# A change to a kernel

A Trainium2 kernel in raw Bass. Each change is traced through the code before it is run; then its result is given, and at the end why.

## The inputs

From the reference program:

~~~python
D_MODEL = 1024
BATCH = 1
SEQ = 256
DEPTH = 1
HEAD_DIM = 64
N_NSA_HEADS = 8
N_NSA_KV = 2
NSA_REP = N_NSA_HEADS // N_NSA_KV
N_FOX_HEADS = 4
N_SB_HEADS = 4
D_NSA = N_NSA_HEADS * HEAD_DIM
D_FOX = N_FOX_HEADS * HEAD_DIM
D_SB = N_SB_HEADS * HEAD_DIM
D_MIX = D_NSA + D_FOX + D_SB
N_NSA_BRANCH = 3
CMP_LEN = 32
CMP_STRIDE = 16
CMP_HIDDEN = 128
SEL_LEN = 64
SEL_TOPK = 16
WINDOW = 512
Q_BLOCK = 128
N_EXPERTS = 32
TOP_K = 4
D_EXPERT = D_MODEL
SWIGLU_LIMIT = 7.0
SWIGLU_ALPHA = 1.702
MOE_BLOCK = 256
DEEPNORM_ALPHA = (2 * DEPTH) ** 0.25
DEEPNORM_BETA = (8 * DEPTH) ** -0.25
LN_EPS = 1e-5
RMS_EPS = 1e-6
NEG_INF = -1e30
FORGET_BIAS_INIT = 3.0
COL_NSA_Q = D_NSA
COL_NSA_KV = N_NSA_BRANCH * 2 * N_NSA_KV * HEAD_DIM
COL_NSA_GATE = N_NSA_BRANCH * N_NSA_HEADS
COL_FOX_QKV = 3 * D_FOX
COL_FOX_F = N_FOX_HEADS
COL_SB_QKV = 3 * D_SB
OFF_NSA_KV = COL_NSA_Q
OFF_NSA_GATE = OFF_NSA_KV + COL_NSA_KV
OFF_FOX_QKV = OFF_NSA_GATE + COL_NSA_GATE
F32 = jnp.float32
~~~

The reference program's inputs, by name, type and shape:

~~~text
x: float32 [1, 256, 1024]
w_in: float32 [1, 1024, 2844]
b_in: float32 [1, 2844]
cmp_pos_k: float32 [1, 32, 64]
cmp_pos_v: float32 [1, 32, 64]
cmp_w1_k: float32 [1, 2048, 128]
cmp_w2_k: float32 [1, 128, 64]
cmp_w1_v: float32 [1, 2048, 128]
cmp_w2_v: float32 [1, 128, 64]
g_out: float32 [1, 1024]
w_out: float32 [1, 1024, 1024]
ln1_g: float32 [1, 1024]
ln1_b: float32 [1, 1024]
router_w: float32 [1, 1024, 32]
router_b: float32 [1, 32]
w_gate_up: float32 [1, 32, 1024, 2048]
b_gate_up: float32 [1, 32, 2048]
w_down: float32 [1, 32, 1024, 1024]
b_down: float32 [1, 32, 1024]
ln2_g: float32 [1, 1024]
ln2_b: float32 [1, 1024]
~~~

## The kernel

This version passes the check below. Parts that the changes do not touch are left out, as marked.

~~~python
from contextlib import ExitStack
import concourse.bass as bass
from concourse import mybir
ALU = mybir.AluOpType
ACT = mybir.ActivationFunctionType
AX = mybir.AxisListType
F32 = mybir.dt.float32
BF16 = mybir.dt.bfloat16
U32 = mybir.dt.uint32
I32 = mybir.dt.int32
P = 128
TOKENS = 256
TB = TOKENS // P
D = 1024
KT = D // P
DH = 64
CMP_LEN, CMP_STRIDE, CMP_BLOCKS = 32, 16, 16
N_EXPERTS = 32
TOP_K = 4
PAIRS = N_EXPERTS // 2
IN_ORDER = 3
SLOTS = 64
XSLOTS = 32
MAX_EXTRA = (TOKENS - SLOTS) // XSLOTS
EXPERTS_PADDED = N_EXPERTS + 2
GU_CHUNKS = 4
DN_CHUNKS = 4
assert KT == 2 * GU_CHUNKS == 2 * DN_CHUNKS
ALPHA = 2.0 ** 0.25
SCALE = DH ** -0.5
LN_EPS, RMS_EPS = 1e-5, 1e-6
LIMIT, SWIGLU_ALPHA = 7.0, 1.702
MASKED = -1e30
NOT_ROUTED = -4096.0
N_ROWS, G_OUT_COL = 57, 49
GELU_C = 0.7978845608028654
C_Q, C_KC, C_VC, C_KS, C_VS, C_KW, C_VW, C_GATE = 0, 512, 640, 768, 896, 1024, 1152, 1280
C_FQ, C_FK, C_FV, C_FF, C_BQ, C_BK, C_BV, D_IN = 1304, 1560, 1816, 2072, 2076, 2332, 2588, 2844
V_SEL, V_WIN, V_GATE, V_FOX, V_F, V_SB, V_COLS = 0, 128, 256, 280, 536, 540, 796
W_IN_GROUPS = [(C_KC, C_KS), (C_KS, C_FQ), (0, C_KC), (C_FQ, C_FV), (C_FV, C_BQ), (C_BQ, C_BV), (C_BV, D_IN)]
def slope(head):
    return 2.0 ** (-8.0 * (head + 1) / 8)
def hybrid_layer(nc, x, w_in, b_in, pos_k, pos_v, w1_k, w2_k, w1_v, w2_v, g_out, w_out, ln1_g, ln1_b,
                 router_w, router_b, w_gu, b_gu, w_dn, b_dn, ln2_g, ln2_b, out):
    with ExitStack() as ctx:
        def sb(name, cols, dt=F32):
            return ctx.enter_context(nc.sbuf_tensor(name, [P, cols], dt))
        def sem(name):
            return ctx.enter_context(nc.semaphore(name))
        GU = KT * 2 * D
        WB = sb("WB", 2 * GU + KT * D)
# ... lines 52 to 63 left out
        def w_cols(grp, k, c, n):
            a = W_IN_GROUPS[grp][0]
            return w_in_g[grp][:, k, c - a:c - a + n]
        wo_sb = dn_slot
        def carver(region):
            at = [0]
            def take(cols, **shape):
                a = region[:, at[0]:at[0] + cols]
                at[0] += cols
                if shape:
                    names = " ".join(shape)
                    a = a.rearrange(f"p ({names}) -> p {names}", **shape)
                return a
            return take
        X = sb("X", TB * D)
# ... lines 79 to 100 left out
        ysb = take(1024, n=2, d=512)
# ... lines 102 to 105 left out
        CTx = take(TB * P, b=TB, t=P)
# ... lines 107 to 109 left out
        CT = take(TB * P, b=TB, t=P)
# ... lines 111 to 119 left out
        K = sb("K", 1202)
        take = carver(K[:, :])
        ident = take(P)
# ... lines 123 to 126 left out
        lg = take(TB * N_EXPERTS, b=TB, e=N_EXPERTS)
# ... lines 128 to 140 left out
        before = take(2 * P)
# ... lines 142 to 146 left out
        QUARTER = GU // GU_CHUNKS
# ... lines 148 to 160 left out
        V = take(TB * V_COLS, b=TB, c=V_COLS)
# ... lines 162 to 165 left out
        L = [take(768) for _ in range(3)]
        PT = [take(768) for _ in range(2)]
# ... lines 168 to 173 left out
        VCZ = take(512, h=8, d=DH)
# ... lines 175 to 206 left out
        lt = take(TB * 4, b=TB, h=4)
        ncq = take(TB * 4, b=TB, h=4)
        cmx = take(16)
        csm = take(16)
        ones1 = take(1)
        PB = [ctx.enter_context(nc.psum_tensor(f"PB{i}", [P, 512], F32)) for i in range(8)]
        names = """x_in smalls rows_ld rows_ps bv_ld w1ld wo_ld ln_ld ln2_ld bdn_ld bgu_ld cst zer xt_ps xt_sb proj
        ev_dve ev_act kvp_ok g_in g_exp hid hid_dve hid_act hidt hidt_sb kcv kcv_sb csc cexp_in cexp pc pct
        pct_sb logf lf_act clq clq_sb fb_ps fb_ok tables masks sc ttr exp scaled pts pta ptb pv oscaled
        ssq_acc zs zcp sps zmk spm incl arg aexp ssqm rms_in rms_p op ymix lnstat lnp x1ok x1t x1tsb lgt
        route ract rsum cntp routed xin ysb_ok ysb_dv clip cur cse xclip xcur wt_ps xa ohs oht ga
        xg_ok guc g_ok sig act at actT dn_used ct ct_sb comb xoh xga xxg xct xctd xgu gu xguc xdnc xgok xsig
        xact xat xactT xyd fout outd v_self a_self p_self lgp lgc foldok nx_ok wts_ok ctxz ysbz ctz xgs xgt""".split()
        s = {n: sem("s_" + n) for n in names}
        s_win = [sem(f"s_win{i}") for i in range(len(W_IN_GROUPS))]
        s_gul = [[sem(f"s_gul{e}{c}") for c in range(GU_CHUNKS)] for e in range(2)]
        s_dnl = [[sem(f"s_dnl{e}{c}") for c in range(DN_CHUNKS)] for e in range(2)]
        block = ctx.enter_context(nc.Block())
        feat = [("kc", C_KC, 0), ("vc", C_VC, 0), ("ks", C_KS, 1), ("kw", C_KW, 1),
                ("q0", 0, 2), ("q1", 1, 2), ("q2", 2, 2), ("q3", 3, 2),
                ("fq0", C_FQ, 3), ("fq1", C_FQ + P, 3), ("fk0", C_FK, 3), ("fk1", C_FK + P, 3),
                ("bq0", C_BQ, 5), ("bq1", C_BQ + P, 5), ("bk0", C_BK, 5), ("bk1", C_BK + P, 5)]
        toks = {"vs": (C_VS, 128, V_SEL, 1), "vw": (C_VW, 152, V_WIN, 1), "vf": (C_FV, 260, V_FOX, 4),
                "vb": (C_BV, 256, V_SB, 6)}
        early = ["kc", "vc", "ks", "kw", "vw.0", "vw.1", "q0", "q1", "q2", "q3", "vs.0", "vs.1"]
        late = ["fq0", "fq1", "fk0", "fk1", "vf.0", "vf.1", "bq0", "bq1", "bk0", "bk1", "vb.0", "vb.1"]
        outputs = early + late
        NL = len(outputs) - 2
# ... lines 235 to 248 left out
        NU = len(units)
        NSA = 8
# ... lines 251 to 257 left out
        def need(eng, what):
            n, v = ready[what]
            eng.wait_ge(s[n], v)
        def chain(eng, name):
            n = [0]
            def link(ins):
                n[0] += 1
                ins.then_inc(s[name], 1)
                eng.wait_ge(s[name], n[0])
            return link
        @block.sync
        def _(sp_):
# ... lines 270 to 293 left out
            def load_gu(i, par, c):
                kk = KT // GU_CHUNKS
                src = gu_v[2 * i + par] if isinstance(i, int) else gu_v[bass.ds(2 * i + par, 1)].rearrange("e p h m n -> (e p) h m n")
                sp.dma_start(gu_slot[par][:, kk * c:kk * c + kk, :], src[:, c // 2, 2 * (c % 2):2 * (c % 2) + 2, :]).then_inc(s_gul[par][c], 16)
            def load_dn(i, par, c):
                kk = KT // DN_CHUNKS
                src = dn_v[2 * i + par] if isinstance(i, int) else dn_v[bass.ds(2 * i + par, 1)].rearrange("e p h m n -> (e p) h m n")
                sp.dma_start(dn_slot[:, kk * c:kk * c + kk, :], src[:, c // 2, 2 * (c % 2):2 * (c % 2) + 2, :]).then_inc(s_dnl[par][c], 16)
            def count_extra_blocks(e):
                n = sp.value_load(nx[0:1, e:e + 1] if isinstance(e, int) else nx[0:1, bass.ds(e, 1)], min_val=0, max_val=MAX_EXTRA)
                sp.reg_add(xcount, xcount, n)
            def use_by_extra_blocks(c):
                return sp.snap(sp.snap(xcount, min_val=0, max_val=96) * 4 + (c + 1), min_val=1, max_val=4 * 97)
# ... lines 307 to 335 left out
            for c in range(DN_CHUNKS):
                load_dn(0, 0, c)
            sp.wait_ge(s["nx_ok"], 1)
            def next_gu(i, par):
                for c in range(GU_CHUNKS):
                    xc = use_by_extra_blocks(c)
                    sp.wait_ge(s["guc"], i * (2 * GU_CHUNKS) + (par * GU_CHUNKS + c + 1))
                    sp.wait_ge(s["xguc"], xc)
                    load_gu(i + 1, par, c)
            def next_dn(i, par):
                for c in range(DN_CHUNKS):
                    xc = use_by_extra_blocks(c)
                    sp.wait_ge(s["dn_used"], i * (2 * DN_CHUNKS) + (par * DN_CHUNKS + c + 1))
                    sp.wait_ge(s["xdnc"], xc)
                    load_dn(i + par, 1 - par, c)
# ... lines 351 to 366 left out
            for b in range(TB):
                for h in range(2):
                    sp.wait_ge(s["fout"], 2 * b + h + 1)
                    sp.dma_start(out[0, P * b:P * b + P, 512 * h:512 * h + 512], yf[:, b, 512 * h:512 * h + 512])\
                      .then_inc(s["outd"], 16)
            sp.wait_ge(s["outd"], 16 * 2 * TB)
        @block.gpsimd
        def _(pool):
# ... lines 375 to 384 left out
            pool.iota(dist[:, 0:P], [[1, P]], base=0, channel_multiplier=-1,
                      allow_small_or_imprecise_dtypes=True).then_inc(s["tables"], 1)
            pool.iota(dist[:, P:384], [[1, 256]], base=-P, channel_multiplier=-1,
                      allow_small_or_imprecise_dtypes=True).then_inc(s["tables"], 1)
            for t in (bqz, kv2[0], kv2[1]):
                pool.memset(t, 0.0).then_inc(s["zer"], 1)
# ... lines 391 to 396 left out
            pool.iota(iota_s, [[1, SLOTS]], base=0, channel_multiplier=0,
                      allow_small_or_imprecise_dtypes=True).then_inc(s["tables"], 1)
            link(pool.iota(pidx, [[0, SLOTS]], base=0, channel_multiplier=1, allow_small_or_imprecise_dtypes=True))
            pool.tensor_scalar(pidx[32:64, :], pidx[32:64, :], -32.0, None, ALU.add).then_inc(s["tables"], 1)
# ... lines 401 to 409 left out
            pool.iota(dc, [[-P, TB], [CMP_STRIDE, 16]], base=CMP_LEN - 1, channel_multiplier=-1,
                      allow_small_or_imprecise_dtypes=True).then_inc(s["masks"], 1)
            link(pool.memset(vmask, 1.0))
            link(sel_op(out=vmask, in_=vmask, compare_op=ALU.is_ge, fill=0.0, base=0, pattern=[[-16, 8]],
# ... lines 414 to 432 left out
                    pool.wait_ge(s["masks"], 6)
                pool.tensor_tensor(zm[j], zc[j], strict_add, ALU.add).then_inc(s["zmk"], 1)
            for g in range(3):
                pool.wait_ge(s["rms_in"], g + 1)
                pool.tensor_tensor(rms[:, 2 * g:2 * g + 2], rms[:, 2 * g:2 * g + 2], half[:, 0:2], ALU.pow)\
                    .then_inc(s["rms_p"], 1)
            def reciprocal_deviation(n):
                pool.wait_ge(s["lnstat"], n + 1)
                o = 24 + 4 * (n % 2)
                pool.tensor_tensor(st[:, o + 2:o + 3], st[:, o + 1:o + 2], half[:, 0:1], ALU.pow).then_inc(s["lnp"], 1)
            for b in range(TB):
                reciprocal_deviation(b)
            pool.wait_ge(s["x1ok"], 2 * TB)
            pool.memset(ysb, 0.0).then_inc(s["ysbz"], 1)
            for b in range(TB):
                reciprocal_deviation(TB + b)
        @block.scalar
        def _(act):
            link = chain(act, "a_self")
            for dst, src in ((w2sb[:, 0:DH], w2_k[0]), (w2sb[:, DH:2 * DH], w2_v[0]),
                             (rb, router_b[0:1, :].broadcast_to([P, N_EXPERTS]))):
                act.dma_start(dst, src).then_inc(s["smalls"], 16)
            for b in (1, 3):
                act.wait_ge(s["xt_ps"], b + 1)
                act.activation(xT[:, 2 * b:2 * b + 2, :].rearrange("p k t -> p (k t)"), PB[b][:, :], ACT.Copy)\
                   .then_inc(s["xt_sb"], 1)
            act.wait_ge(s["kvp_ok"], 1)
            act.wait_ge(s["zer"], 3)
            def bias_copy(dst, src, name, p0, p1):
                return act.activation(dst, src, ACT.Identity, bias=cols[p0:p1, bcol[name]:bcol[name] + 1])
# ... lines 463 to 485 left out
            def exps(u):
                act.wait_ge(s["ttr"], u + 1)
                l = L[u % 3]
                for c, (a, b) in enumerate(((0, 128), (128, 256), (256, 512), (512, 768))):
                    ins = act.activation(l[:, a:b], l[:, a:b], ACT.Exp, bias=nmx[u % 3][:, c:c + 1],
                                         accum_out=sm[u % 3][:, c:c + 1])
                ins.then_inc(s["exp"], 1)
            def pta(u):
                act.wait_ge(s["pts"], 2 * u + 1)
                if u >= 2:
                    act.wait_ge(s["pv"], u - 1)
                act.activation(PT[u % 2][:, 0:384], PB[4][:, 0:384], ACT.Copy).then_inc(s["pta"], 1)
            def squares(i):
                kind, r = o_order[i]
                last = {"nsa": 2 * r + 2, "fox": 9 + r, "sb": NU + 1 + r}[kind]
                act.wait_ge(s["pv"], last)
                ps = PB[6 + i % 2][:, 0:256]
                g = {"nsa": 0, "fox": 1, "sb": 2}[kind]
                first = r == 0
                if not first:
                    act.wait_ge(s["ssq_acc"], sum(1 for k, rr_ in o_order[:i] if rr_ > 0))
                link(act.activation(ssq[:, g, :] if first else sq, ps, ACT.Square))
                act.activation(oT[:, i, :], ps, ACT.Copy, scale=cols[:, G_OUT_COL + i:G_OUT_COL + i + 1]).then_inc(s["oscaled"], 1)
            for t in range(NSA + 3):
                if t < NSA:
                    exps(t)
                if t == 1:
                    act.wait_ge(s["pct"], 1)
                    act.activation(PcT, PB[5][:, 0:256], ACT.Copy).then_inc(s["pct_sb"], 1)
                if 2 <= t < NSA + 2:
                    pta(t - 2)
# ... lines 517 to 542 left out
                squares(i)
            act.wait_ge(s["op"], 12)
            act.dma_start(bgu[0:N_EXPERTS, :], b_gu[0]).then_inc(s["bgu_ld"], 16)
            act.dma_start(bgu[32:32 + N_EXPERTS, 0:D], b_gu[0][:, D:2 * D]).then_inc(s["bgu_ld"], 16)
            for b in range(TB):
                for h in range(2):
                    act.wait_ge(s["x1t"], 2 * b + h + 1)
                    act.activation(x1T[:, 4 * h:4 * h + 4, P * b:P * b + P],
                                   PB[x1t_bank(b, h)][:, :].rearrange("p (k t) -> p k t", k=4), ACT.Copy)\
                       .then_inc(s["x1tsb"], 1)
                act.wait_ge(s["lgp"], b + 1)
                act.activation(lgT[:, b, :], PB[b][:, 0:P], ACT.Copy).then_inc(s["lgc"], 1)
            act.wait_ge(s["ysbz"], 1)
            act.dma_start(ysb[0:N_EXPERTS, :, :], b_dn[0].rearrange("e (h d) -> e h d", h=2)).then_inc(s["bdn_ld"], 16)
            for b in range(TB):
                act.wait_ge(s["ract"], b + 1)
                act.activation(lg[:, b, :], lg[:, b, :], ACT.Exp).then_inc(s["rsum"], 1)
            def slots_to_sbuf(h, bank, n):
                act.wait_ge(s["ga"], n)
                act.activation(xg[:, 4 * h:4 * h + 4, :].rearrange("p k s -> p (k s)"), PB[bank][:, :], ACT.Copy)\
                   .then_inc(s["xg_ok"], 1)
            slots_to_sbuf(0, 6, 1)
            slots_to_sbuf(1, 7, 2)
            xcount = act.alloc_register("act_extra_blocks")
            act.reg_mov(xcount, 0)
            def extra_slots():
                act.reg_add(xcount, xcount, 1)
                xc = act.snap(xcount, min_val=1, max_val=96)
                act.wait_ge(s["xga"], xc)
                act.activation(xrows, PB[4][:, 0:256], ACT.Copy).then_inc(s["xgs"], 1)
                act.wait_ge(s["xgt"], xc)
                act.activation(yx[:, 0:KT * XSLOTS], PB[4][:, 256:512], ACT.Copy).then_inc(s["xxg"], 1)
            def extra_sigmoid():
                act.wait_ge(s["xgok"], act.snap(xcount, min_val=1, max_val=96))
                act.activation(act_x[0:64, :], gt[0:64, :], ACT.Gelu_apprx_sigmoid).then_inc(s["xsig"], 1)
            def extra_act_copy():
                xc = act.snap(xcount, min_val=1, max_val=96)
                act.wait_ge(s["xct"], xc)
                act.activation(CTx[:, :, :].rearrange("p b t -> p (b t)"), PB[7][:, 0:256], ACT.Copy)\
                   .then_inc(s["xctd"], 1)
                act.wait_ge(s["xat"], xc)
                act.activation(actTx[:, :, :].rearrange("p c s -> p (c s)"), PB[6][:, 0:256], ACT.Copy)\
                   .then_inc(s["xactT"], 1)
            def extra_outputs():
                act.wait_ge(s["xdnc"], act.snap(act.snap(xcount, min_val=0, max_val=96) * 4 + DN_CHUNKS, min_val=1, max_val=4 * 97))
                act.activation(yx, PB[6][:, :], ACT.Copy).then_inc(s["xyd"], 1)
            def sigmoid(n):
                act.wait_ge(s["g_ok"], n)
                act.activation(act_sb, gt, ACT.Gelu_apprx_sigmoid).then_inc(s["sig"], 1)
            def act_columns(bank, n):
                act.wait_ge(s["at"], n)
                act.activation(actT[:, :, :].rearrange("p c s -> p (c s)"), PB[bank][:, :], ACT.Copy)\
                   .then_inc(s["actT"], 1)
            def combine_weights(n):
                act.wait_ge(s["ct"], n)
                act.wait_ge(s["comb"], n)
                act.activation(CT[:, :, :].rearrange("p b t -> p (b t)"), PB[6][:, 0:256], ACT.Copy)\
                   .then_inc(s["ct_sb"], 1)
            def expert_output(e, n):
                act.wait_ge(s["dn_used"], n * DN_CHUNKS)
                act.activation(ysb[64 * e:64 * e + 64, 1, :], PB[7][64:128, :], ACT.Copy).then_inc(s["ysb_ok"], 1)
            def extra_blocks(t):
                n = act.value_load(nx[0:1, t:t + 1] if isinstance(t, int) else nx[0:1, bass.ds(t, 1)], min_val=0,
                                   max_val=MAX_EXTRA)
                with act.If(n > 0):
                    with act.Fori(0, n):
                        extra_slots()
                        extra_sigmoid()
                        extra_act_copy()
                        extra_outputs()
                act.nop()
            act.wait_ge(s["wt_ps"], 1)
            act.wait_ge(s["ctz"], 1)
            act.activation(CT[0:N_EXPERTS, :, :].rearrange("p b t -> p (b t)"), PB[7][0:N_EXPERTS, 0:256],
                           ACT.Copy).then_inc(s["ysb_ok"], 1)
            sigmoid(1)
            act.wait_ge(s["nx_ok"], 1)
            extra_blocks(0)
            act_columns(5, 1)
            combine_weights(1)
            expert_output(0, 1)
            with act.Fori(0, PAIRS - 1) as i:
                sigmoid(2 * i + 2)
                slots_to_sbuf(0, 6, 2 * i + 3)
                act_columns(5, 2 * i + 2)
                slots_to_sbuf(1, 4, 2 * i + 4)
                extra_blocks(2 * i + 1)
# ... lines 630 to 641 left out
            act.wait_ge(s["ct"], PAIRS + 1)
            act.activation(CT_last[:, :, :].rearrange("p b t -> p (b t)"), PB[6][:, 0:256], ACT.Copy).then_inc(s["ct_sb"], 1)
            sigmoid(N_EXPERTS)
            act_columns(5, N_EXPERTS)
            extra_blocks(N_EXPERTS - 1)
            act.wait_ge(s["dn_used"], N_EXPERTS * DN_CHUNKS)
            act.activation(y_last[64:128, :], PB[7][64:128, :], ACT.Copy).then_inc(s["ysb_ok"], 1)
        @block.tensor
        def _(pe):
            mm_, tr = pe.matmul, pe.transpose
            def every_fourth(a, m):
                return a.rearrange("p (q m) -> p m q", m=4)[:, m, :]
            def mm(o, l, r, start, stop):
                return mm_(o, l, r, start=start, stop=stop, skip_group_check=True)
# ... lines 656 to 663 left out
            pe.wait_ge(s["rows_ld"], 16 * 8)
            tr(PB[7][:, 0:N_ROWS], rows[0:N_ROWS, :], ident[0:N_ROWS, 0:N_ROWS]).then_inc(s["rows_ps"], 1)
            pe.wait_ge(s["xt_sb"], 4)
            def project(n):
# ... lines 668 to 703 left out
            pe.wait_ge(s["hid_dve"], 2)
            tr(PB[5][:, 0:64], hx[0:64, :], ident[0:64, 0:64]).then_inc(s["hidt"], 1)
            project(9)
            pe.wait_ge(s["hidt_sb"], 1)
            pe.wait_ge(s["smalls"], 48)
            mm(PB[6][0:64, 0:32], w2sb[:, 0:DH], hidT[:, 0:32], True, True)
            mm(PB[6][64:128, 0:32], w2sb[:, 0:DH], hidT[:, 0:32], True, True)
            mm(PB[7][:, 0:DH], hidV, w2sb[:, DH:2 * DH], True, True).then_inc(s["kcv"], 1)
            project(10)
            pe.wait_ge(s["kcv_sb"], 1)
# ... lines 714 to 763 left out
            def gate_sums():
                pe.wait_ge(s["logf"], 1)
                pe.wait_ge(s["tables"], 11)
                pe.wait_ge(s["ttr"], NSA)
                mm(PB[3][:, 0:4], le_ones[:, 0:P], lf[:, 0, :], True, True)
                mm(PB[3][:, 4:8], le_ones[:, P:256], lf[:, 0, :], False, False)
                mm(PB[3][:, 4:8], le_ones[:, 0:P], lf[:, 1, :], False, True).then_inc(s["clq"], 1)
            def gate_rows():
                pe.wait_ge(s["clq_sb"], 1)
                pe.wait_ge(s["logf"], 3)
                for h in range(4):
                    ps = PB[2 + h // 2][:, 256 * (h % 2):256 * (h % 2) + 256]
                    mm(ps, lfb[:, 0, h, :], le_ones, h % 2 == 0, False)
                    ins = mm(ps[:, P:256], lfb[:, 1, h, :], le_ones[:, 0:P], False, True)
                ins.then_inc(s["fb_ps"], 1)
# ... lines 779 to 796 left out
            def sb_scores(j):
                mm(PB[0][:, 0:256], bk[:, j, P:256], bqz[:, j, :, P:256], True, True)
                mm(PB[1][:, :], bk[:, j, 0:P], bqz[:, j, :, :], True, True).then_inc(s["zs"], 1)
            def sb_sums(j):
                pe.wait_ge(s["spm"], j + 1)
                v0 = PB[2 * j + 1][:, :].rearrange("p (h t) -> p h t", h=2)
                mm(PB[2 * j + 1][:, :], neg_ge, sp[j][:, 0:512], True, False)
                mm(v0[:, :, P:256], le_ones[:, P:256], sp[j][:, 512:768], False, True)
                mm(PB[2 * j][:, 0:256], neg_ge, sp[j][:, 512:768], True, True).then_inc(s["incl"], 1)
            def sb_values(j):
                i = 6 + j
                pe.wait_ge(s["oscaled"], i - 1)
                pe.wait_ge(s["aexp"], j + 1)
                for h in range(2):
                    c = V_SB + P * j + DH * h
                    o = PB[6 + i % 2][64 * h:64 * h + 64, :]
                    mm(o[:, 0:256], V[:, 0, c:c + DH], zm[j][:, 256 * h:256 * h + 256], True, False)
                    ins = mm(o[:, P:256], V[:, 1, c:c + DH], zm[j][:, 512 + P * h:512 + P * h + P], False, True)
                ins.then_inc(s["pv"], 1)
            def group_squares(g):
                pe.wait_ge(s["ssq_acc"], (3, 4, 5)[g])
                if g > 0:
                    pe.wait_ge(s["rms_in"], g)
                for b in range(TB):
                    mm(PB[0][:, 2 * g + b:2 * g + b + 1], ssq[:, g, P * b:P * b + P], ones1, g == 0 and b == 0,
                       True).then_inc(s["ssqm"], 1)
# ... lines 823 to 870 left out
            pe.wait_ge(s["ln_ld"], 48)
            pe.wait_ge(s["foldok"], 1)
            for b in range(TB):
                for h in range(2):
                    pe.wait_ge(s["x1ok"], 2 * b + h + 1)
                    if b == 1 and h == 0:
                        pe.wait_ge(s["ymix"], 12)
# ... lines 878 to 885 left out
                for k in range(KT):
# ... lines 887 to 889 left out
                    ins = mm(PB[b][q:q + 32, 0:P], rw[:, k, :], x1T[:, k, P * b:P * b + P], k < 4, k >= 4)
                ins.then_inc(s["lgp"], 1)
                pe.wait_ge(s["lgc"], b + 1)
                mm(PB[b][:, 256:256 + N_EXPERTS], lgT[:, b, :], fold, True, True).then_inc(s["lgt"], 1)
            pe.wait_ge(s["route"], 1)
            mm(PB[2][:, 0:32], before[:, 0:P], msk[:, 0, :], True, False)
# ... lines 896 to 898 left out
            mm(PB[2][:, 32:64], before[:, 0:P], msk[:, 1, :], False, False)
            mm(PB[2][:, 64:96], before[:, P:256], msk[:, 1, :], False, True).then_inc(s["cntp"], 1)
            acc = lambda b, h: PB[2 * b + h]
            def gather(h, bank, parts=range(4)):
                for k in parts:
                    for b in range(TB):
                        ins = mm(PB[bank][:, P * k:P * k + P], x_sb[:, b, P * (4 * h + k):P * (4 * h + k) + P],
                                 oh[:, b, :], k == 0 and b == 0, b == TB - 1)
                if k == 3:
                    ins.then_inc(s["ga"], 1)
            def combine(parts=range(4)):
                for n in parts:
                    b, h = n // 2, n % 2
                    ins = mm(acc(b, h)[:, :], CT[:, b, :], ysb[:, h, :], False, False)
                if n == 3:
                    ins.then_inc(s["comb"], 1)
            def gate_up_chunk(c, e):
                for k in range(2 * c, 2 * c + 2):
                    for n in range(4):
                        ins = mm(PB[4 + n // 2][64 * (n % 2):64 * (n % 2) + 64, :], xg[:, k, 64 * e:64 * e + 64],
                                 gu_slot[e][:, k, 512 * n:512 * n + 512], k == 0, False)
                return ins
            def extra_gate_up_chunk(c, e):
                for k in range(2 * c, 2 * c + 2):
                    for n in range(4):
                        ins = mm(PB[6][32 * n:32 * n + 32, :], xgx[:, k % 2, k // 2, :],
                                 gu_slot[e][:, k, 512 * n:512 * n + 512], k == 0, False)
                return ins
            def gate_up_bias(e):
                for n in range(4):
                    r = 32 * (n // 2)
                    ins = mm(PB[4 + n // 2][64 * (n % 2):64 * (n % 2) + 64, :], sel[r:r + 32, e, :],
                             bgu[r:r + 32, 512 * (n % 2):512 * (n % 2) + 512], False, True)
                return ins
            def extra_gate_up_bias(e):
                for n in range(4):
                    ins = mm(PB[6][32 * n:32 * n + 32, :], sel[0:32, e, 0:XSLOTS],
                             bgu[0:32, 512 * n:512 * n + 512], False, True)
                return ins
            def gate_up(e, loaded, n):
                for c in range(GU_CHUNKS):
                    pe.wait_ge(s_gul[e][c], 16 * loaded)
                    gate_up_chunk(c, e).then_inc(s["guc"], 1)
                pe.wait_ge(s["oht"], n)
                gate_up_bias(e).then_inc(s["gu"], 1)
            def down_chunk(c):
                for k in range(2 * c, 2 * c + 2):
                    for h in range(2):
                        ins = mm(PB[7][64 * h:64 * h + 64, :], actT[:, k % 4, 64 * (k // 4):64 * (k // 4) + 64],
                                 dn_slot[:, k, 512 * h:512 * h + 512], k == 0, k == KT - 1)
                return ins
            def extra_down_chunk(c):
                for k in range(2 * c, 2 * c + 2):
                    for h in range(2):
                        r = 64 * h + 32 * (k % 2)
                        ins = mm(PB[6][r:r + 32, :], actTx[:, k % 4, 32 * (k // 4):32 * (k // 4) + 32],
                                 dn_slot[:, k, 512 * h:512 * h + 512], k < 2, k >= KT - 2)
                return ins
            def down(e, loaded, n, first=False):
                pe.wait_ge(s["actT"], n)
                if not first:
                    pe.wait_ge(s["ysb_ok"], n)
                    pe.wait_ge(s["ysb_dv"], n - 1)
                for c in range(DN_CHUNKS):
                    pe.wait_ge(s_dnl[e][c], 16 * loaded)
                    down_chunk(c).then_inc(s["dn_used"], 1)
            def act_transposes(n):
                pe.wait_ge(s["act"], n)
                for c in range(4):
                    ins = tr(PB[5][:, P * c:P * c + P], every_fourth(act_sb, c), ident)
                ins.then_inc(s["at"], 1)
            def weight_transposes():
                for b in range(TB):
                    ins = tr(PB[6][:, P * b:P * b + P], ohw[:, b, :], ident)
                ins.then_inc(s["ct"], 1)
            pe.wait_ge(s["ohs"], 1)
            gather(0, 6)
            gather(1, 7)
            def clear_outputs():
                pe.wait_ge(s["ctxz"], 1)
                pe.wait_ge(s["nx_ok"], 1)
                zeros = CTx[:, 0, :].bitcast(BF16)
                for b in range(TB):
                    for h in range(2):
                        for q in range(2):
                            mm(acc(b, h)[:, 256 * q:256 * q + 256], zeros[:, 0:P], zeros[:, 0:256], q == 0, False)
            def expert_weight_transposes():
                pe.wait_ge(s["wts_ok"], 1)
                for b in range(TB):
                    ins = tr(PB[7][0:N_EXPERTS, P * b:P * b + P], lg[:, b, :], ident)
                ins.then_inc(s["wt_ps"], 1)
            xcount = pe.alloc_register("pe_extra_blocks")
            pe.reg_mov(xcount, 0)
            def extra_gather():
                pe.reg_add(xcount, xcount, 1)
                xc = pe.snap(xcount, min_val=1, max_val=96)
                pe.wait_ge(s["xoh"], xc)
                for b in range(TB):
                    for q in range(4):
                        ins = mm(PB[4][32 * q:32 * q + 32, 0:256], ohx[:, b, :], x_sb[:, b, 256 * q:256 * q + 256],
                                 b == 0, b == TB - 1)
                ins.then_inc(s["xga"], 1)
                pe.wait_ge(s["xgs"], xc)
                for h in range(2):
                    ins = tr(PB[4][:, 256 + P * h:256 + P * h + P], xrows[:, P * h:P * h + P], ident)
                ins.then_inc(s["xgt"], 1)
                pe.wait_ge(s["xxg"], xc)
            def extra_act_transposes():
                xc = pe.snap(xcount, min_val=1, max_val=96)
                pe.wait_ge(s["xact"], pe.snap(xc + 1, min_val=2, max_val=97))
                for b in range(TB):
                    ins = tr(PB[7][:, P * b:P * b + P], ohwx[:, b, :], ident)
                ins.then_inc(s["xct"], 1)
                for c in range(4):
                    ins = tr(PB[6][:, 64 * c:64 * c + 64], every_fourth(act_x[0:64, :], c), ident[0:64, 0:64])
                ins.then_inc(s["xat"], 1)
            def extra_combine():
                xc = pe.snap(xcount, min_val=1, max_val=96)
                pe.wait_ge(s["xyd"], xc)
                for b in range(TB):
                    for h in range(2):
                        mm(acc(b, h)[:, :], CTx[64 * h:64 * h + 64, b, :], yx[64 * h:64 * h + 64, :], False, False)
            def extra_blocks(e, loaded, t, pb4_pb6_copied, copies, outputs_copied):
                count = pe.value_load(nx[0:1, t:t + 1] if isinstance(t, int) else nx[0:1, bass.ds(t, 1)], min_val=0,
                                      max_val=MAX_EXTRA)
                with pe.If(count > 0):
                    with pe.Fori(0, count):
                        pe.wait_ge(s[pb4_pb6_copied], copies)
                        extra_gather()
                        for c in range(GU_CHUNKS):
                            extra_gate_up_chunk(c, e).then_inc(s["xguc"], 1)
                        extra_gate_up_bias(e).then_inc(s["xgu"], 1)
                        pe.wait_ge(s["ysb_ok"], outputs_copied + 1)
                        if not (isinstance(outputs_copied, int) and outputs_copied == 0):
                            pe.wait_ge(s["ysb_dv"], outputs_copied)
                        extra_act_transposes()
                        xc = pe.snap(xcount, min_val=1, max_val=96)
                        pe.wait_ge(s["xctd"], xc)
                        pe.wait_ge(s["xactT"], xc)
                        for c in range(DN_CHUNKS):
                            pe.wait_ge(s_dnl[e][c], 16 * loaded)
                            extra_down_chunk(c).then_inc(s["xdnc"], 1)
                        extra_combine()
                pe.nop()
            pe.wait_ge(s["xg_ok"], 2)
            pe.wait_ge(s["bgu_ld"], 32)
            gate_up(0, 1, 1)
            expert_weight_transposes()
            clear_outputs()
            extra_blocks(0, 1, 0, "act", 1, 0)
            pe.wait_ge(s["ysb_ok"], 1)
            pe.wait_ge(s["bdn_ld"], 16)
            combine()
            act_transposes(1)
            weight_transposes()
            down(0, 1, 1, first=True)
            with pe.Fori(0, PAIRS - 1) as i:
                gate_up(1, i + 1, 2 * i + 2)
                pe.wait_ge(s["ohs"], i + 2)
                pe.wait_ge(s["ct_sb"], i + 1)
                gather(0, 6)
                pe.wait_ge(s["g_ok"], 2 * i + 2)
                gather(1, 4, range(2))
                act_transposes(2 * i + 2)
                gather(1, 4, range(2, 4))
# ... lines 1064 to 1066 left out
                gate_up(0, i + 2, 2 * i + 3)
                pe.wait_ge(s["ysb_ok"], 2 * i + 3)
                pe.wait_ge(s["ysb_dv"], 2 * i + 2)
                combine(range(3))
# ... lines 1071 to 1075 left out
            def outputs_of_30(b):
                for h in range(2):
                    mm(acc(b, h)[:, :], CT[0:64, b, :], ysb[0:64, h, :], False, False)
            def last_weight_transposes():
                pe.wait_ge(s["ohs"], PAIRS + 2)
                pe.wait_ge(s["ct_sb"], PAIRS)
                for b in range(TB):
                    ins = tr(PB[6][:, P * b:P * b + P], ohw_last[:, b, :], ident)
                ins.then_inc(s["ct"], 1)
            for c in range(GU_CHUNKS):
                pe.wait_ge(s_gul[1][c], 16 * PAIRS)
                gate_up_chunk(c, 1).then_inc(s["guc"], 1)
                if c == 0:
                    pe.wait_ge(s["ysb_ok"], N_EXPERTS)
                    pe.wait_ge(s["ysb_dv"], N_EXPERTS - 1)
                if c < 2:
# ... lines 1092 to 1103 left out
            down(1, PAIRS, N_EXPERTS)
            pe.wait_ge(s["ysb_ok"], N_EXPERTS + 1)
            pe.wait_ge(s["ysb_dv"], N_EXPERTS)
            for b in range(TB):
                for h in range(2):
                    mm(acc(b, h)[:, :], CT_last[64 * h:64 * h + 64, b, :], y_last[64 * h:64 * h + 64, :], False, True)\
                        .then_inc(s["comb"], 1)
        @block.vector
        def _(dve):
# ... lines 1113 to 1117 left out
            link(tt(fold, fold, ident[:, 64:96], ALU.add))
            tt(fold, fold, ident[:, 96:128], ALU.add).then_inc(s["foldok"], 1)
            for r in range(4):
                for g in range(2):
# ... lines 1122 to 1199 left out
            def compressed_probabilities():
                dve.wait_ge(s["cexp"], 1)
                link(dve.tensor_reduce(csm, Lc3, AX.X, ALU.add))
                link(dve.reciprocal(csm, csm))
                for b in range(TB):
                    c3 = csm[:, 8 * b:8 * b + 8].rearrange("p (r g) -> p r g", g=2)
                    ins = stt(c3, c3, avail[:, b:b + 1], gs[:, b, 0:8].rearrange("p (g r) -> p r g", g=2), ALU.mult,
                              ALU.mult)
                link(ins)
                tt(Lc3, Lc3, csm.unsqueeze(2).broadcast_to([P, 16, 16]), ALU.mult).then_inc(s["pc"], 1)
# ... lines 1210 to 1237 left out
            def ptb(u):
                dve.wait_ge(s["pts"], 2 * u + 2)
                if u >= 2:
                    dve.wait_ge(s["pv"], u - 1)
                cp(PT[u % 2][:, 384:768], PB[5][:, 0:384]).then_inc(s["ptb"], 1)
            def add_square(i):
                kind, r = o_order[i]
                if r > 0:
                    dve.wait_ge(s["oscaled"], i + 1)
                    a = ssq[:, {"nsa": 0, "fox": 1, "sb": 2}[kind], :]
                    tt(a, a, sq, ALU.add).then_inc(s["ssq_acc"], 1)
                    dve.wait_ge(s["ssq_acc"], sum(1 for _, q in o_order[:i + 1] if q > 0))
# ... lines 1250 to 1280 left out
            def copy_sb_scores(j):
                dve.wait_ge(s["zs"], j + 1)
                cp(zc[j][:, 512:768], PB[0][:, 0:256])
                cp(zc[j][:, 0:512], PB[1][:, :]).then_inc(s["zcp"], 1)
            def softplus(j):
                dve.wait_ge(s["sps"], j + 1)
                dve.wait_ge(s["zmk"], j + 1)
                link(stt(sp[j], zc[j], 0.0, sp[j], ALU.max, ALU.add))
                tt(sp[j], sp[j], strict_01, ALU.mult).then_inc(s["spm"], 1)
            def sb_exponent(j):
                dve.wait_ge(s["incl"], j + 1)
                tt(zm[j][:, 512:768], zm[j][:, 512:768], PB[2 * j][:, 0:256], ALU.add)
                tt(zm[j][:, 0:512], zm[j][:, 0:512], PB[2 * j + 1][:, :], ALU.add).then_inc(s["arg"], 1)
# ... lines 1294 to 1307 left out
            def mean_square(g):
                dve.wait_ge(s["ssqm"], 2 * g + 2)
                ts(rms[:, 2 * g:2 * g + 2], PB[0][:, 2 * g:2 * g + 2], 1.0 / (512, 256, 256)[g], RMS_EPS, ALU.mult,
                   ALU.add).then_inc(s["rms_in"], 1)
            def add_mixed(n):
                g, b, h = op_order[n]
                dve.wait_ge(s["op"], n + 1)
                dve.wait_ge(s["rms_p"], g + 1)
                if n > 0:
                    dve.wait_ge(s["ymix"], n)
                yh = y[:, b, 512 * h:512 * h + 512]
                stt(yh, PB[op_bank[n]][:, :], rms[:, 2 * g + b:2 * g + b + 1], yh, ALU.mult, ALU.add)\
                    .then_inc(s["ymix"], 1)
# ... lines 1321 to 1332 left out
            def half_stats(v, b, h):
                return dve.bn_stats(st[:, 12 * b + 6 * h:12 * b + 6 * h + 6], v[:, b, 512 * h:512 * h + 512])
            def by_rows(a):
                return a.rearrange("p (m q) -> p q m", q=P)
            def in_order(a):
                return a.rearrange("p (q m) -> p q m", q=P)
# ... lines 1339 to 1351 left out
            for b in range(TB):
# ... lines 1353 to 1359 left out
                for ins in norm(y, b, b + 1, lng, lnb, x_sb, "ln_ld", by_rows, in_order):
                    ins.then_inc(s["x1ok"], 1)
            def route(b):
                dve.wait_ge(s["lgt"], b + 1)
                link(tt(lg[:, b, :], PB[b][:, 256:256 + N_EXPERTS], rb, ALU.add))
                link(dve.max(m8[:, b, :], lg[:, b, :]))
                link(dve.max_index(idx8[:, 8 * b:8 * b + 8], m8[:, b, :], lg[:, b, :]))
                link(cp(idx4f[:, 4 * b:4 * b + 4], idx8[:, 8 * b:8 * b + 4]))
                link(tt(oh4[:, b, :, :], iota_s[:, 0:N_EXPERTS].unsqueeze(2).broadcast_to([P, N_EXPERTS, 4]),
                        idx4f[:, 4 * b:4 * b + 4].unsqueeze(1).broadcast_to([P, N_EXPERTS, 4]), ALU.is_equal))
                dve.tensor_reduce(msk[:, b, :], oh4[:, b, :, :], AX.X, ALU.add).then_inc(s["route"], 1)
                ts(lg[:, b, :], lg[:, b, :], m8[:, b, 0:1], None, ALU.subtract).then_inc(s["ract"], 1)
            dve.wait_ge(s["x1ok"], 2 * TB)
            route(0)
            dve.memset(CTx, 0.0).then_inc(s["ctxz"], 1)
            dve.memset(posm[:, N_EXPERTS:, :], NOT_ROUTED)
            dve.memset(wts[:, N_EXPERTS:, :], 0.0)
            dve.memset(ecnt[:, 0:1], 0.0)
            link(dve.memset(ecnt[:, 1:2], 1.0))
            route(1)
            dve.wait_ge(s["cntp"], 1)
            dve.wait_ge(s["route"], 2)
            pm = posm[:, 0:N_EXPERTS, :].rearrange("p e b -> p b e")
            link(stt(pm, PB[2][:, 0:2 * N_EXPERTS].rearrange("p (b e) -> p b e", b=TB), -NOT_ROUTED, msk, ALU.add, ALU.mult))
            ts(pm, pm, NOT_ROUTED, None, ALU.add).then_inc(s["routed"], 1)
            dve.wait_ge(s["routed"], 1)
            tt(oh.rearrange("p b (e s) -> p b e s", e=2), iota_s.unsqueeze(1).unsqueeze(1).broadcast_to([P, TB, 2, SLOTS]),
# ... lines 1387 to 1391 left out
            for j in range(1, MAX_EXTRA):
                dst = nx[:, 0:N_EXPERTS] if j == MAX_EXTRA - 1 else n_sum[j % 2]
                ins = stt(dst, count, float(SLOTS + XSLOTS * j), n_sum[(j - 1) % 2], ALU.is_gt, ALU.add)
                if j < MAX_EXTRA - 1:
                    link(ins)
            ins.then_inc(s["nx_ok"], 1)
            for b in range(TB):
                dve.wait_ge(s["rsum"], b + 1)
                link(dve.tensor_tensor_reduce(lg[:, b, :], lg[:, b, :], msk[:, b, :], 1.0, 0.0, ALU.mult, ALU.add,
                                              row1[:, b:b + 1]))
                link(dve.reciprocal(row1[:, b:b + 1], row1[:, b:b + 1]))
                link(ts(lg[:, b, :], lg[:, b, :], row1[:, b:b + 1], None, ALU.mult))
                ins = cp(wts[:, 0:N_EXPERTS, b], lg[:, b, :])
                if b == 0:
                    link(ins)
            ins.then_inc(s["wts_ok"], 1)
            dve.memset(CT, 0.0).then_inc(s["ctz"], 1)
            dve.wait_ge(s["wts_ok"], 1)
            def one_hots(step):
                ins = None
                for e in range(2):
                    for b in range(TB):
                        pc, wc = curp[:, 2 * e + b:2 * e + b + 1], curw[:, 2 * e + b:2 * e + b + 1]
                        ts(oh[:, b, 64 * e:64 * e + 64], iota_s, pc, None, ALU.is_equal)
                        ins = ts(ohw[:, b, 64 * e:64 * e + 64], iota_s, pc, wc, ALU.is_equal, ALU.mult)
                ins.then_inc(s["ohs"], 1)
            def expert_rows(e):
                ts(sel[:, e, :], pidx, ecnt[:, e:e + 1], None, ALU.is_equal).then_inc(s["oht"], 1)
            def next_expert_rows(e, n):
                ts(ecnt[:, e:e + 1], ecnt[:, e:e + 1], 2.0, None, ALU.add).then_inc(s["cse"], 1)
                dve.wait_ge(s["cse"], n)
                expert_rows(e)
            for e in range(2):
                for b in range(TB):
                    ins = ts(ohw[:, b, 64 * e:64 * e + 64], iota_s, posm[:, e, b:b + 1], wts[:, e, b:b + 1],
                             ALU.is_equal, ALU.mult)
            ins.then_inc(s["xact"], 1)
            expert_rows(0)
            expert_rows(1)
            def activations(gate, up, rows, a, g_ok, clip, sig, done, count):
                g, u, a = gt[0:rows, :], ut[0:rows, :], a[0:rows, :]
                ts(g, gate, LIMIT, None, ALU.min).then_inc(s[g_ok], 1)
                ts(u, up, LIMIT, -LIMIT, ALU.min, ALU.max).then_inc(s[clip], 1)
                dve.wait_ge(s[clip], count)
                dve.wait_ge(s[sig], count)
                stt(a, u, 1.0, a, ALU.add, ALU.mult).then_inc(s[done], 1)
# ... lines 1438 to 1455 left out
            def extra_activations(E1):
                xc = dve.snap(xcount, min_val=1, max_val=96)
                dve.wait_ge(s["act"], E1)
                dve.wait_ge(s["xact"], xc)
                dve.wait_ge(s["xgu"], xc)
                activations(PB[6][0:64, :], PB[6][64:128, :], 2 * XSLOTS, act_x, "xgok", "xclip", "xsig", "xact", xc)
            def expert_activations(n):
                dve.wait_ge(s["gu"], n)
                activations(PB[4][:, :], PB[5][:, :], P, act_sb, "g_ok", "clip", "sig", "act", n)
            def expert_output(e, n):
                dve.wait_ge(s["dn_used"], n * DN_CHUNKS)
                cp(ysb[64 * e:64 * e + 64, 0, :], PB[7][0:64, :]).then_inc(s["ysb_dv"], 1)
            def extra_count(t):
                return dve.value_load(nx[0:1, t:t + 1] if isinstance(t, int) else nx[0:1, bass.ds(t, 1)], min_val=0,
                                      max_val=MAX_EXTRA)
            def first_extra_slots(t):
                at = (lambda a: a[:, t:t + 1, :]) if isinstance(t, int) else (lambda a: a[:, bass.ds(t, 1), :])
                n = extra_count(t)
                with dve.If(n > 0):
                    ts(curx, at(posm).rearrange("p e b -> p (e b)"), -float(SLOTS - XSLOTS), None, ALU.add)
                    cp(xw, at(wts).rearrange("p e b -> p (e b)")).then_inc(s["xin"], 1)
                    dve.reg_add(xexperts, xexperts, 1)
                    extra_one_hots()
                dve.nop()
            def extra_blocks(t, activations_done):
                n = extra_count(t)
                with dve.If(n > 0):
                    extra_activations(activations_done)
                dve.nop()
                with dve.If(n > 1):
                    with dve.Fori(1, n):
                        extra_one_hots()
                        extra_activations(activations_done)
                dve.nop()
            def next_one_hots(i):
                cp(curp, posm[:, 2:4, :].rearrange("p e b -> p (e b)") if isinstance(i, int) else
                   posm[:, bass.ds(2 * i + 2, 2), :].rearrange("p e b -> p (e b)"))
                cp(curw, wts[:, 2:4, :].rearrange("p e b -> p (e b)") if isinstance(i, int) else
                   wts[:, bass.ds(2 * i + 2, 2), :].rearrange("p e b -> p (e b)")).then_inc(s["cur"], 1)
                dve.wait_ge(s["cur"], i + 1)
                dve.wait_ge(s["ct"], i + 1)
                dve.wait_ge(s["ga"], 2 * i + 2)
                one_hots(1)
# ... lines 1499 to 1526 left out
            for b in range(TB):
                o = 24 + 4 * b
                for h in range(2):
                    dve.wait_ge(s["comb"], PAIRS + 1 + 2 * b + h)
                    ins = dve.bn_stats(st[:, 12 * b + 6 * h:12 * b + 6 * h + 6], PB[2 * b + h][:, :])
                link(ins)
# ... lines 1533 to 1546 left out
_INS = ['x', 'w_in', 'b_in', 'cmp_pos_k', 'cmp_pos_v', 'cmp_w1_k', 'cmp_w2_k', 'cmp_w1_v', 'cmp_w2_v', 'g_out', 'w_out',
        'ln1_g', 'ln1_b', 'router_w', 'router_b', 'w_gate_up', 'b_gate_up', 'w_down', 'b_down', 'ln2_g', 'ln2_b']
_OUTS = [((1, 256, 1024), 'float32')]
def kernel(**inputs):
# ... lines 1551 to 1556 left out
    for name in _INS:
        a = _np.ascontiguousarray(inputs[name])
        arrays[f"in_{name}_dram"] = a
        args.append(nc.dram_tensor(f"in_{name}_dram", a.shape, _mybir.dt.from_np(a.dtype), kind="ExternalInput").ap())
    for i, (shape, dtype) in enumerate(_OUTS):
        dt = _mybir.dt.from_np(_np.dtype(dtype))
        args.append(nc.dram_tensor(f"out_{i}_dram", shape, dt, kind="ExternalOutput").ap())
# ... lines 1564 to 1567 left out
~~~

## The check

Each version is built for the chip and then run in the instruction-level simulator with its race detector on. The run must end, and the outputs must be finite and agree with the reference within bounds. A version can fail by a data race, a semaphore race, a deadlock, NaN or inf, wrong values, a read of memory that it has not written, or a refusal by the build. The simulator fills memory that was never written with NaN and refuses most reads of bytes that still belong to an earlier tile.

## Change 1, to the kernel above

~~~diff
--- before.py
+++ after.py
@@ -216,7 +216,7 @@
         ssq_acc zs zcp sps zmk spm incl arg aexp ssqm rms_in rms_p op ymix lnstat lnp x1ok x1t x1tsb lgt
         route ract rsum cntp routed xin ysb_ok ysb_dv clip cur cse xclip xcur wt_ps xa ohs oht ga
         xg_ok guc g_ok sig act at actT dn_used ct ct_sb comb xoh xga xxg xct xctd xgu gu xguc xdnc xgok xsig
-        xact xat xactT xyd fout outd v_self a_self p_self lgp lgc foldok nx_ok wts_ok ctxz ysbz ctz xgs xgt""".split()
+        xact xat xactT xyd fout outd v_self a_self p_self lgp lgc foldok nx_ok wts_ok xgs xgt""".split()
         s = {n: sem("s_" + n) for n in names}
         s_win = [sem(f"s_win{i}") for i in range(len(W_IN_GROUPS))]
         s_gul = [[sem(f"s_gul{e}{c}") for c in range(GU_CHUNKS)] for e in range(2)]
@@ -442,8 +442,6 @@
                 pool.tensor_tensor(st[:, o + 2:o + 3], st[:, o + 1:o + 2], half[:, 0:1], ALU.pow).then_inc(s["lnp"], 1)
             for b in range(TB):
                 reciprocal_deviation(b)
-            pool.wait_ge(s["x1ok"], 2 * TB)
-            pool.memset(ysb, 0.0).then_inc(s["ysbz"], 1)
             for b in range(TB):
                 reciprocal_deviation(TB + b)
         @block.scalar
@@ -552,8 +550,10 @@
                        .then_inc(s["x1tsb"], 1)
                 act.wait_ge(s["lgp"], b + 1)
                 act.activation(lgT[:, b, :], PB[b][:, 0:P], ACT.Copy).then_inc(s["lgc"], 1)
-            act.wait_ge(s["ysbz"], 1)
-            act.dma_start(ysb[0:N_EXPERTS, :, :], b_dn[0].rearrange("e (h d) -> e h d", h=2)).then_inc(s["bdn_ld"], 16)
+            act.wait_ge(s["x1ok"], 2 * TB)
+            for r in range(4):
+                h = r % 2
+                act.dma_start(ysb[32 * r:32 * r + 32, h, :], b_dn[0][:, 512 * h:512 * h + 512]).then_inc(s["bdn_ld"], 16)
             for b in range(TB):
                 act.wait_ge(s["ract"], b + 1)
                 act.activation(lg[:, b, :], lg[:, b, :], ACT.Exp).then_inc(s["rsum"], 1)
@@ -612,9 +612,7 @@
                         extra_outputs()
                 act.nop()
             act.wait_ge(s["wt_ps"], 1)
-            act.wait_ge(s["ctz"], 1)
-            act.activation(CT[0:N_EXPERTS, :, :].rearrange("p b t -> p (b t)"), PB[7][0:N_EXPERTS, 0:256],
-                           ACT.Copy).then_inc(s["ysb_ok"], 1)
+            act.activation(CT[:, 0, :], PB[1][:, 0:P], ACT.Copy).then_inc(s["ysb_ok"], 1)
             sigmoid(1)
             act.wait_ge(s["nx_ok"], 1)
             extra_blocks(0)
@@ -974,19 +972,17 @@
             pe.wait_ge(s["ohs"], 1)
             gather(0, 6)
             gather(1, 7)
-            def clear_outputs():
-                pe.wait_ge(s["ctxz"], 1)
-                pe.wait_ge(s["nx_ok"], 1)
-                zeros = CTx[:, 0, :].bitcast(BF16)
-                for b in range(TB):
-                    for h in range(2):
-                        for q in range(2):
-                            mm(acc(b, h)[:, 256 * q:256 * q + 256], zeros[:, 0:P], zeros[:, 0:256], q == 0, False)
             def expert_weight_transposes():
                 pe.wait_ge(s["wts_ok"], 1)
-                for b in range(TB):
-                    ins = tr(PB[7][0:N_EXPERTS, P * b:P * b + P], lg[:, b, :], ident)
+                for r in range(4):
+                    ins = mm(PB[1][32 * r:32 * r + 32, 0:P], lg[:, r // 2, :], ident, True, True)
                 ins.then_inc(s["wt_ps"], 1)
+            def expert_biases():
+                pe.wait_ge(s["nx_ok"], 1)
+                for r in range(4):
+                    b, h = r // 2, r % 2
+                    ins = mm(acc(b, h)[:, :], CT[32 * r:32 * r + 32, 0, :], ysb[32 * r:32 * r + 32, h, :], True, False)
+                ins.then_inc(s["comb"], 1)
             xcount = pe.alloc_register("pe_extra_blocks")
             pe.reg_mov(xcount, 0)
             def extra_gather():
@@ -1040,15 +1036,14 @@
                             extra_down_chunk(c).then_inc(s["xdnc"], 1)
                         extra_combine()
                 pe.nop()
+            expert_weight_transposes()
             pe.wait_ge(s["xg_ok"], 2)
             pe.wait_ge(s["bgu_ld"], 32)
             gate_up(0, 1, 1)
-            expert_weight_transposes()
-            clear_outputs()
+            pe.wait_ge(s["ysb_ok"], 1)
+            pe.wait_ge(s["bdn_ld"], 64)
+            expert_biases()
             extra_blocks(0, 1, 0, "act", 1, 0)
-            pe.wait_ge(s["ysb_ok"], 1)
-            pe.wait_ge(s["bdn_ld"], 16)
-            combine()
             act_transposes(1)
             weight_transposes()
             down(0, 1, 1, first=True)
@@ -1371,7 +1366,6 @@
                 ts(lg[:, b, :], lg[:, b, :], m8[:, b, 0:1], None, ALU.subtract).then_inc(s["ract"], 1)
             dve.wait_ge(s["x1ok"], 2 * TB)
             route(0)
-            dve.memset(CTx, 0.0).then_inc(s["ctxz"], 1)
             dve.memset(posm[:, N_EXPERTS:, :], NOT_ROUTED)
             dve.memset(wts[:, N_EXPERTS:, :], 0.0)
             dve.memset(ecnt[:, 0:1], 0.0)
@@ -1405,7 +1399,6 @@
                 if b == 0:
                     link(ins)
             ins.then_inc(s["wts_ok"], 1)
-            dve.memset(CT, 0.0).then_inc(s["ctz"], 1)
             dve.wait_ge(s["wts_ok"], 1)
             def one_hots(step):
                 ins = None
~~~

### Trace

1. The hunks, in order.
- Names: `ctxz`, `ysbz`, `ctz` go.
- Pool: `memset(ysb, 0.0)` goes, with its wait on `x1ok` >= 4.
- ACT, load: one DMA into `ysb[0:32, :, :]` becomes four, `ysb[32r:32r+32, r%2, :]`, each adding 16 to `bdn_ld`, behind `x1ok` >= 4.
- ACT, copy: `CT[0:32, :, :]` from PB[7] becomes `CT[:, 0, :]` from `PB[1][:, 0:P]`. It still increments `ysb_ok`, and the wait on `ctz` goes.
- PE, definitions: `clear_outputs` goes. `expert_weight_transposes` becomes four matmuls into PB[1], and `expert_biases` is new, writing PB[0..3] and incrementing `comb`.
- PE, order: weights before `gate_up(0, 1, 1)`. Afterwards come the waits on `ysb_ok` 1 and `bdn_ld` 64, the biases, then the extra blocks. The first `combine()` goes.
- DVE: the memsets of CTx and CT go.

2. Shapes of the weight matmuls. For r = 0..3, `lg[:, r // 2, :]` is [128, 32] stationary and `ident` is [128, 128] moving, so the output is `lg.T`, 32 x 128. It lands at PB[1] partitions 0, 32, 64 and 96, columns 0..127. Both operands are F32 in SBUF. Each output takes its own column tile, and every `start=True` clears only its own quadrant of the bank, by the Trainium skill's PSUM page. All 128 partitions are therefore written before `wt_ps` reaches 1, and matmuls complete in program order.

3. Who else holds PB[1] at that moment? ACT read `PB[1][:, 0:P]` into `lgT`, and PE passed `lgc` >= 2. DVE read `PB[1][:, 256:288]` in `route(1)` through a linked `tt`. PE now waits for `wts_ok`, which DVE raises later in its stream, after that link. The gathers went to PB[6] and PB[7]. Neither old reader can overlap the new writes.

4. Is `lg` final when PE reads it? For each b, the reduction, reciprocal and scaling are linked, and the last `cp` carries `wts_ok`. The `cp` instructions only read `lg`. PE sees the masked, normalised weights of both token blocks.

5. The ACT copy waits for `wt_ps` 1 and writes `CT[:, 0, :]`. Partition 32r + e then holds the weight of expert e for block r // 2. Is the removed wait on `ctz` needed? It ordered this write after the DVE memset of CT, and that memset is gone. Earlier DVE work is behind `wts_ok`, then `wt_ps`.

6. Bias rows. `b_dn[0]` is [32, 1024], and `[:, 512 * h:512 * h + 512]` is [32, 512], matching `ysb[32r:32r+32, h, :]`. The four destinations are disjoint. Four DMAs give 64, and PE waits for the full 64, so no partial count can release it. The old one-DMA threshold of 16 went with the hunk.

7. Could those DMAs hit bytes still live under another name? The old Pool memset wrote all of `ysb` after `x1ok` >= 4, and the same condition now stands on ACT just before the DMAs. The four `x1ok` increments come from the second-half norm instructions of DVE, whose waits sit in the omitted `norm`. ACT has also passed `lgp` 2, which follows PE's reads of `x1T`. Work before x1, Pool's included, feeds the DVE chain before those increments. The removed Pool wait guarded only the memset; the next Pool calls wait on `lnstat` themselves.

8. `expert_biases`: r = 0 gives b 0, h 0 (PB[0]); r = 1 gives 0, 1 (PB[1]); r = 2 gives 1, 0 (PB[2]); r = 3 gives 1, 1 (PB[3]). Stationary is `CT[32r:32r+32, 0, :]` (K 32, M 128) and moving is `ysb[32r:32r+32, r % 2, :]` (K 32, N 512). Both start at partition 32r, one of 0/32/64/96, as the skill's TensorE page asks of row tiles. The half loaded in step 6 is the half read. The output is 128 x 512 F32, exactly one bank.

9. Different row tiles may run together; do they meet in one bank? Each of the four writes its own bank. Bank 1 was also written by the weight matmuls, but the ACT copy's `ysb_ok` is awaited between them, so both the old write and the read are finished.

10. Readers of the other banks: PB[0] was read by ACT (`lgc`) and by `route(0)`. PB[2] was read by the `stt` into `pm`, which precedes `nx_ok`. For PB[3], `x1t_bank` is not printed; its ACT copies raise `x1tsb`, and ACT ran them before the `lgT` copies that PE awaited through `lgc`. The `ymix` 12 wait covers the out-projection. The banks are free.

11. Accumulation state. `start=True` now sets the bits over all 512 columns and four quadrants of each accumulator. `extra_combine` and later `combine` calls use `False`, so they add to the bias. Before, zeros were laid down and the bias came after the extra blocks; the sum is the same up to rounding order.

12. Counts. `comb` gained one from the old `combine()` and gains one from `expert_biases`, so `combine_weights(1)` waits for 1 and DVE's final `PAIRS + 1 + ...` thresholds keep their meaning. `ysb_ok` also gains one as before, and `extra_blocks(..., 0)` asks for `outputs_copied + 1` = 1.

13. Does anything read unwritten bytes now that the memsets are gone? `ysb[64:96, 1, :]` and `ysb[96:128, 0, :]` hold nothing from the DMAs. The bias matmuls skip them. The first full read is `combine(range(3))` at i = 0, behind `ysb_ok` 3 and `ysb_dv` 2, meaning both halves of experts 0 and 1 (expert 1's call is in omitted lines, but the counts require it). `CT[:, 1, :]` is filled by `combine_weights(1)`, and PE waits for `ct_sb` 1 before that combine. Trips i = 7 and 14 ask for `ysb_ok` 17 and 31 over buffers already full.

14. CTx: its zeros fed only `clear_outputs`. `extra_act_copy` writes all 256 columns on 128 partitions before `xctd`, and PE waits for that before `extra_combine`.

15. Overwrites of the bias operands: `combine_weights(1)` waits for `comb` 1. Both `expert_output(0, 1)` copies wait for `dn_used` 4, issued on PE after the biases. PB[7] is free for `down(first=True)`, because `xg_ok` 2 was awaited, the weights no longer use it, and in an extra block PE waits for `xctd` after its transposes into PB[7].

16. Deadlock? PE needs `wts_ok`; DVE needs `rsum` 2 from ACT; ACT needs `x1ok` 4 and `ract`, all earlier. ACT then takes `ga` 1 and 2, already issued by PE before the weights, and waits for `wt_ps`. PE's `gate_up` needs `oht` 1, which DVE gives after `wts_ok`. PE's `ysb_ok` wait is met by ACT before `sigmoid(1)`, and the DMAs were issued earlier. No cycle appears.

17. Weighing. No fault was found. The riskiest new access is the bias write with `start=True` into PB[1], whose low columns ACT has just read; `pe.wait_ge(s["ysb_ok"], 1)` before `expert_biases()` closes it. Leftover risk lies in omitted lines that might name a removed semaphore. The forecast is a pass.

Verdict before the run: it passes the check (chance of passing: 90 in 100).

### Result

The version passed the check. It also gave the right result on a Trainium2 chip.

## Why change 1 passed

A near version failed with a data race:

~~~text
PsumBankConflict: PSUM bank conflict (core 0): Activation READ(PB7) and the earlier PE WRITE(PB7) both use PSUM bank 7, partitions 0-31, and nothing orders them: the earlier instruction is PE instruction #558 and engine Activation is only synchronized with PE instructions through #557.
Prior Instruction I-2011 :  PE Matmult wait:S[s_wts_ok]>=1 out=[dt.float32@PB7_set:[[512, 32], [1, 128]]] in=[dt.float32@K_set:[[1202, 128], [1, 128]], dt.float32@K_set+392:[[1202, 128], [1, 32]]] start_tensor_calc=True stop_tensor_calc=True tile_size=(128, 32) tile_position=(0, 0) 
[cut]
~~~

From that version to this one:

~~~diff
--- before.py
+++ after.py
@@ -613,5 +613,5 @@
                 act.nop()
             act.wait_ge(s["wt_ps"], 1)
-            act.activation(CT[:, 0, :], PB[7][:, 0:P], ACT.Copy).then_inc(s["ysb_ok"], 1)
+            act.activation(CT[:, 0, :], PB[1][:, 0:P], ACT.Copy).then_inc(s["ysb_ok"], 1)
             sigmoid(1)
             act.wait_ge(s["nx_ok"], 1)
@@ -976,5 +976,5 @@
                 pe.wait_ge(s["wts_ok"], 1)
                 for r in range(4):
-                    ins = mm(PB[7][32 * r:32 * r + 32, 0:P], lg[:, r // 2, :], ident, True, True)
+                    ins = mm(PB[1][32 * r:32 * r + 32, 0:P], lg[:, r // 2, :], ident, True, True)
                 ins.then_inc(s["wt_ps"], 1)
             def expert_biases():
@@ -982,5 +982,6 @@
                 for r in range(4):
                     b, h = r // 2, r % 2
-                    mm(acc(b, h)[:, :], CT[32 * r:32 * r + 32, 0, :], ysb[32 * r:32 * r + 32, h, :], True, False)
+                    ins = mm(acc(b, h)[:, :], CT[32 * r:32 * r + 32, 0, :], ysb[32 * r:32 * r + 32, h, :], True, False)
+                ins.then_inc(s["comb"], 1)
             xcount = pe.alloc_register("pe_extra_blocks")
             pe.reg_mov(xcount, 0)
~~~

The weakest place is `expert_weight_transposes()`, which now runs before `pe.wait_ge(s["xg_ok"], 2)`. At that point ACT may still be in `slots_to_sbuf(1, 7, 2)`, reading all of PB[7]. The lines that keep it right are the PB[1] output of the weight matmuls and the matching `PB[1][:, 0:P]` copy. Earlier ACT reads of PB[1] are covered by `pe.wait_ge(s["lgc"], b + 1)`, and the DVE read in `route(1)` by `wts_ok`.

The near version sent these matmuls to PB[7]. The message shows the prior instruction waiting on `s_wts_ok`, writing PB7 at `tile_position=(0, 0)`, so it is the r = 0 weight matmul. ACT was synchronised through #557, likely the last matmul of `gather(1, 7)`, whose increment meets `ga` 2. The reader is likely the `slots_to_sbuf(1, 7, 2)` copy; the message does not name its line. `wts_ok` comes from DVE and says nothing about that copy.

The repair also adds `ins.then_inc(s["comb"], 1)` to `expert_biases()`. The message does not concern that line, but `combine_weights(1)` waits for `comb` 1, as step 12 counts.

In the kernel before change 1 the PB[7] transposes stood after `pe.wait_ge(s["xg_ok"], 2)`, which protected them. The deciding rule is in the message and the Trainium skill's PSUM page: two engines on one bank and quadrant must be ordered.

The trace in hindsight. The forecast was right. Step 3 decided it: the gathers hold PB[6] and PB[7], while both old readers of PB[1] are ordered before the weight matmuls. Step 7 calls the `x1ok` increments "the second-half norm instructions"; that rests on the left-out `norm`, and the PE wait `2 * b + h + 1` points to one increment per half. Step 13 names two slices without DMA data; `ysb[0:32, 1, :]` and `ysb[32:64, 0, :]` are two more, covered by the same `ysb_ok` 3 and `ysb_dv` 2. Step 17 ranks the bias write as riskiest, though the near version broke at the weight write. The pass settles the doubt about left-out lines naming a removed semaphore.

To carry over. When PE work moves ahead of a wait such as `xg_ok`, list the PSUM banks whose readers that wait covered, and check that the moved instructions write none of them, or that another wait orders each reader.
